# Token norms and forget-gate transposes moved from TensorE to VectorE block transposes and small DMAs

A Trainium2 kernel in Tile, reviewed for correctness before it was run.

## The reference

~~~python
import jax, jax.numpy as jnp
from jax import lax
import numpy as np
D_MODEL = 2048
BATCH = 1
SEQ = 256
DEPTH = 2
A_WIDTH = D_MODEL // 2
A_HEADS = 8
A_HEAD_DIM = A_WIDTH // A_HEADS
GMLP_CHUNK = 128
B_WIDTH = D_MODEL // 2
B_HEAD_DIM = 128
B_HEADS = B_WIDTH // B_HEAD_DIM
HGRN_CHUNK = 64
C_HEAD_DIM = 128
C_HEADS = D_MODEL // C_HEAD_DIM
ATTN_BLOCK = 128
FFN_HIDDEN = ((8 * D_MODEL // 3 + 255) // 256) * 256
CONV_WIDTH = 3
RMS_EPS = 1e-6
N_AB = (DEPTH + 1) // 2
N_C = DEPTH // 2
AB_IN = 2 * A_WIDTH + 4 * B_WIDTH
C_IN = 4 * D_MODEL + C_HEADS
kernel_name = "hybrid_gmlp_hgrn2_fox_convffn"
def rms_norm(x, gain):
    xf = x.astype(jnp.float32)
    y = xf * lax.rsqrt(jnp.mean(xf * xf, axis=-1, keepdims=True) + RMS_EPS)
    return (y * gain.astype(jnp.float32)).astype(x.dtype)
def hgrn2(q, f_logit, i, g, lower_bound, o_gain):
    bsz, seq, _ = q.shape
    dt = q.dtype
    f32 = jnp.float32
    shp = (bsz, seq, B_HEADS, B_HEAD_DIM)
    fl = f_logit.astype(f32).reshape(shp)
    lb = lower_bound.astype(f32).reshape(B_HEADS, B_HEAD_DIM)
    log_f = jnp.logaddexp(jnp.log(lb), jnp.log1p(-lb) + jax.nn.log_sigmoid(fl))
    k = (1.0 - lb) * jax.nn.sigmoid(-fl)
    nc = seq // HGRN_CHUNK
    def chunks(t):
        return t.reshape(bsz, nc, HGRN_CHUNK, B_HEADS, -1).transpose(1, 0, 3, 2, 4)
    qc = chunks(q.astype(f32).reshape(shp))
    kc = chunks(k)
    vc = chunks(i.astype(f32).reshape(shp))
    lfc = chunks(log_f)
    mask = jnp.tril(jnp.ones((HGRN_CHUNK, HGRN_CHUNK), dtype=bool))
    def step(state, xs):
        q_c, k_c, v_c, lf_c = xs
        G = jnp.cumsum(lf_c, axis=2)
        o_inter = jnp.einsum('bhtk,bhkv->bhtv', q_c * jnp.exp(G), state)
        diff = G[:, :, :, None, :] - G[:, :, None, :, :]
        decay = jnp.exp(jnp.where(mask[:, :, None], diff, -jnp.inf))
        scores = jnp.einsum('bhtk,bhtsk,bhsk->bhts', q_c, decay, k_c)
        o_intra = jnp.einsum('bhts,bhsv->bhtv', scores, v_c)
        G_end = G[:, :, -1:, :]
        new_state = (jnp.exp(G_end[:, :, 0, :])[..., None] * state
                     + jnp.einsum('bhsk,bhsv->bhkv', k_c * jnp.exp(G_end - G), v_c))
        return new_state, o_inter + o_intra
    s0 = jnp.zeros((bsz, B_HEADS, B_HEAD_DIM, B_HEAD_DIM), f32)
    _, o = lax.scan(step, s0, (qc, kc, vc, lfc))
    o = o.transpose(1, 0, 3, 2, 4).reshape(shp)
    o = rms_norm(o, o_gain) * jax.nn.silu(g.astype(f32).reshape(shp))
    return o.reshape(bsz, seq, B_WIDTH).astype(dt)
def mixer_ab(h, w_in, sp_w, sp_b, v_gain, lower_bound, o_gain, w_out):
    bsz, seq, _ = h.shape
    cuts = [A_WIDTH, 2 * A_WIDTH, 2 * A_WIDTH + B_WIDTH,
            2 * A_WIDTH + 2 * B_WIDTH, 2 * A_WIDTH + 3 * B_WIDTH]
    u, v, q, f, i, g = jnp.split(h @ w_in, cuts, axis=-1)
    u = jax.nn.gelu(u, approximate=False)
    v = jax.nn.gelu(v, approximate=False)
    v = rms_norm(v.reshape(bsz, seq, A_HEADS, A_HEAD_DIM), v_gain.reshape(A_HEADS, A_HEAD_DIM))
    v = v.reshape(bsz, seq // GMLP_CHUNK, GMLP_CHUNK, A_HEADS, A_HEAD_DIM)
    w_causal = sp_w * jnp.tril(jnp.ones((GMLP_CHUNK, GMLP_CHUNK), sp_w.dtype))
    mixed = jnp.einsum('hts,bcshd->bcthd', w_causal, v) + sp_b.T[:, :, None]
    y_a = u * mixed.reshape(bsz, seq, A_WIDTH)
    y_b = hgrn2(q, f, i, g, lower_bound, o_gain)
    return jnp.concatenate([y_a, y_b], axis=-1) @ w_out
def mixer_c(h, w_in, b_f, q_gain, k_gain, w_out):
    bsz, seq, _ = h.shape
    shp = (bsz, seq, C_HEADS, C_HEAD_DIM)
    q, k, v, g, f = jnp.split(h @ w_in, [D_MODEL, 2 * D_MODEL, 3 * D_MODEL, 4 * D_MODEL], axis=-1)
    q = rms_norm(q.reshape(shp), q_gain)
    k = rms_norm(k.reshape(shp), k_gain)
    v = v.reshape(shp)
    log_f = jax.nn.log_sigmoid(f.astype(jnp.float32) + b_f.astype(jnp.float32))
    c = jnp.cumsum(log_f, axis=1).transpose(0, 2, 1)
    scale = C_HEAD_DIM ** -0.5
    outs = []
    for blk in range(seq // ATTN_BLOCK):
        lo, hi = blk * ATTN_BLOCK, (blk + 1) * ATTN_BLOCK
        s = jnp.einsum('bthd,bshd->bhts', q[:, lo:hi], k[:, :hi]).astype(jnp.float32) * scale
        s = s + c[:, :, lo:hi, None] - c[:, :, None, :hi]
        causal = (lo + jnp.arange(ATTN_BLOCK))[:, None] >= jnp.arange(hi)[None, :]
        p = jax.nn.softmax(jnp.where(causal, s, -jnp.inf), axis=-1).astype(v.dtype)
        outs.append(jnp.einsum('bhts,bshd->bthd', p, v[:, :hi]))
    o = jnp.concatenate(outs, axis=1).reshape(bsz, seq, D_MODEL) * jax.nn.sigmoid(g)
    return o @ w_out
def conv_ffn(h, w_up, conv_w, conv_b, w_down):
    seq = h.shape[1]
    z = h @ w_up
    zp = jnp.pad(z, ((0, 0), (CONV_WIDTH - 1, 0), (0, 0)))
    z = sum(conv_w[j] * zp[:, j:j + seq] for j in range(CONV_WIDTH)) + conv_b
    a, b = jnp.split(z, 2, axis=-1)
    return (jax.nn.silu(a) * b) @ w_down
def setup_inputs(seed: int = 0) -> dict:
    key = jax.random.key(seed)
    ks = jax.random.split(key, 20)
    f32 = jnp.float32
    def dense(k, shape, fan_in):
        return jax.random.normal(k, shape, f32) * (fan_in ** -0.5)
    def gain(k, shape):
        return 1.0 + 0.02 * jax.random.normal(k, shape, f32)
    def small(k, shape, s=0.02):
        return s * jax.random.normal(k, shape, f32)
    return {
        "x": jax.random.normal(ks[0], (BATCH, SEQ, D_MODEL), f32),
        "mix_norm": gain(ks[1], (DEPTH, D_MODEL)),
        "ab_w_in": dense(ks[2], (N_AB, D_MODEL, AB_IN), D_MODEL),
        "ab_sp_w": dense(ks[3], (N_AB, A_HEADS, GMLP_CHUNK, GMLP_CHUNK), GMLP_CHUNK),
        "ab_sp_b": small(ks[4], (N_AB, A_HEADS, GMLP_CHUNK)),
        "ab_v_norm": gain(ks[5], (N_AB, A_WIDTH)),
        "hgrn_gamma": small(ks[6], (DEPTH + 1, B_WIDTH)),
        "hgrn_o_norm": gain(ks[7], (N_AB, B_HEAD_DIM)),
        "ab_w_out": dense(ks[8], (N_AB, A_WIDTH + B_WIDTH, D_MODEL), A_WIDTH + B_WIDTH),
        "c_w_in": dense(ks[9], (N_C, D_MODEL, C_IN), D_MODEL),
        "c_b_f": small(ks[10], (N_C, C_HEADS), 0.1),
        "c_q_norm": gain(ks[11], (N_C, C_HEAD_DIM)),
        "c_k_norm": gain(ks[12], (N_C, C_HEAD_DIM)),
        "c_w_out": dense(ks[13], (N_C, D_MODEL, D_MODEL), D_MODEL),
        "ffn_norm": gain(ks[14], (DEPTH, D_MODEL)),
        "ffn_w_up": dense(ks[15], (DEPTH, D_MODEL, 2 * FFN_HIDDEN), D_MODEL),
        "ffn_conv_w": dense(ks[16], (DEPTH, CONV_WIDTH, 2 * FFN_HIDDEN), CONV_WIDTH),
        "ffn_conv_b": small(ks[17], (DEPTH, 2 * FFN_HIDDEN)),
        "ffn_w_down": dense(ks[18], (DEPTH, FFN_HIDDEN, D_MODEL), FFN_HIDDEN),
    }
def reference(x, mix_norm, ab_w_in, ab_sp_w, ab_sp_b, ab_v_norm, hgrn_gamma, hgrn_o_norm,
              ab_w_out, c_w_in, c_b_f, c_q_norm, c_k_norm, c_w_out, ffn_norm, ffn_w_up,
              ffn_conv_w, ffn_conv_b, ffn_w_down):
    lb_table = jnp.cumsum(jax.nn.softmax(hgrn_gamma.astype(jnp.float32), axis=0), axis=0)
    for l in range(DEPTH):
        j = l // 2
        h = rms_norm(x, mix_norm[l])
        if l % 2 == 0:
            h = mixer_ab(h, ab_w_in[j], ab_sp_w[j], ab_sp_b[j], ab_v_norm[j],
                         lb_table[l], hgrn_o_norm[j], ab_w_out[j])
        else:
            h = mixer_c(h, c_w_in[j], c_b_f[j], c_q_norm[j], c_k_norm[j], c_w_out[j])
        x = x + h
        h = rms_norm(x, ffn_norm[l])
        x = x + conv_ffn(h, ffn_w_up[l], ffn_conv_w[l], ffn_conv_b[l], ffn_w_down[l])
    return x
_drawn_inputs = setup_inputs
def setup_inputs(seed=0):
    import zlib
    import numpy as np
    out = dict(_drawn_inputs(seed))
    spreads = {}
    factors = {'ab_sp_b': 5.729,
     'ab_v_norm': 7.688,
     'hgrn_gamma': 8.0,
     'hgrn_o_norm': 5.718,
     'c_b_f': 5.06,
     'c_q_norm': 8.0,
     'c_k_norm': 8.0,
     'ffn_norm': 2.862,
     'ffn_conv_b': 3.042}
    for name, (base, spread) in spreads.items():
        noise = np.random.default_rng([zlib.crc32(name.encode()), seed]).standard_normal(out[name].shape)
        drawn = base * np.exp(spread * noise) if base else spread * noise
        out[name] = __import__('jax').numpy.asarray(drawn.astype(out[name].dtype))
    for name, factor in factors.items():
        out[name] = (out[name] * factor).astype(out[name].dtype)
    return out
~~~

## The kernel before

This version passed the check below.

Parts that the change does not touch are left out, as marked.

~~~python
import math
from contextlib import ExitStack
import concourse.bass as bass
import concourse.tile as tile
from concourse import mybir
from concourse._compat import with_exitstack
F32 = mybir.dt.float32
F32R = mybir.dt.float32r
BF16 = mybir.dt.bfloat16
AF = mybir.ActivationFunctionType
ALU = mybir.AluOpType
AX = mybir.AxisListType
P = 128
HP = P // 2
S = 256
D = 2048
KT = D // P
NH = 8
CH = 16
HID = 5632
HT = HID // P
STEPS = ((3, 1), (3, 1), (3, 2), (2, 0))
BLK = 32
LAG = 6
LAST = 7
WAIT = 2
JOIN = 12
HALF = 8
EPS = 1e-6
WARM = 8
TWO = 4
HOLD = {6: "hold", 8: "late"}
HALVED = 8
AHEAD = {4: 4, 6: 6}
PAUSE = (0, 1, 3, 5, 8, 11, 14)
BEHIND = {6: 8, 8: 12}
LANE = 64
LEVELS = (64, 32, 16, 8, 4, 2, 1)
NL = len(LEVELS)
MCOLS = 2 * (NL + 1) * P
C_MIX, C_FFN, C_GAM = 0, 32, 64
C_ON, C_VN, C_QN, C_KN, C_BF = 88, 89, 97, 98, 99
C_CW = 100
C_CB = C_CW + 2 * 3 * 2 * HT
NPP = C_CB + 2 * 2 * HT
K_ID, K_TRI, K_CM, K_REV = 0, 128, 256, 384
NK = K_REV + P
LNEXP = "natural_log_exp_and_others"
TABLE = {AF.Ln: LNEXP, AF.Exp: LNEXP, AF.Sigmoid: "sigmoid_and_others",
         AF.Gelu: "gelu_and_others", AF.Silu: "silu_and_others"}
@with_exitstack
def tile_trunk(ctx: ExitStack, tc: tile.TileContext, x, pp_d, cst_d, mlev_d, msk_d,
               w_v, w_f, w_g, w_i, w_q, w_u, w_abo, w_cf, w_cqkv, w_cg, w_co, w_up, w_dn, spw_d, spb_d, out):
    nc = tc.nc
    V, SC, PE = nc.vector, nc.scalar, nc.tensor
    cp = ctx.enter_context(tc.tile_pool(name="cp", bufs=1))
    wp = ctx.enter_context(tc.tile_pool(name="wp", bufs=4))
    apool = ctx.enter_context(tc.tile_pool(name="ap", bufs=KT))
    tp = ctx.enter_context(tc.tile_pool(name="tp", bufs=2))
    pm = ctx.enter_context(tc.tile_pool(name="pm", bufs=4, space=bass.MemoryType.PSUM))
    count = [0]
    def nm(base):
        count[0] += 1
        return f"{base}_{count[0]}"
    xT = []
    xload = []
    for c0, n in ((0, 1), (1, 1), (2, 1), (3, 1), (4, 2), (6, 2), (8, 4), (12, 4)):
        t = cp.tile([P, n, S], F32, tag=f"x{c0}", name=f"x{c0}")
        xload.append((t, c0, n))
        xT += [t[:, i] for i in range(n)]
    fetch = {c0: (t, x[:, c0:c0 + n, :]) for t, c0, n in xload}
    pp = cp.tile([P, -(-NPP // LANE) * LANE], F32, tag="pp", name="pp")
    cst = cp.tile([P, NK], F32, tag="cst", name="cst")
    ones = cp.tile([P, P], F32, tag="ones", name="ones")
    one1 = cp.tile([P, LANE], F32, tag="one1", name="one1")[:, 0:1]
    first_dma = nc.sync.dma_start(*fetch[0])
    SC.dma_start(pp[:, 0:C_FFN], pp_d[:, 0:C_FFN])
    V.memset(ones, 1.0)
    V.memset(one1, 1.0)
    ident = cst[:, K_ID:K_ID + P]
    order = mybir.DependencyInfo(mybir.DependencyClass.NoSync, mybir.DependencyReason.DATA)
    epoch = {"set": None, "load": None, "ops": []}
    def act(out_, in_, func, **kw):
        name = TABLE.get(func)
        if name is not None and name != epoch["set"]:
            ld = SC.preload_act_table_set(name)
            for o in epoch["ops"]:
                tc.add_manual_dep(ld.ins, o.ins.name, order, reason="table order")
            epoch.update(set=name, load=ld, ops=[ld])
        r = SC.activation(out_, in_, func, **kw)
        if name is not None:
            tc.add_manual_dep(r.ins, epoch["load"].ins.name, order, reason="table order")
            epoch["ops"].append(r)
        return r
    def view(ap, off, *dims):
        return bass.AP(ap.tensor, ap.offset + off, [list(ap.ap[0])] + [list(d) for d in dims])
    def turned(ap):
        return view(ap, 0, (1, 2), (2, P))
    def bank(tag="px"):
        n = nm(tag)
        return small["pool"].tile([P, 512], F32, tag=tag, name=n, bufs=small[tag])
    small = {}
    def small_banks(stack, **tags):
        small.update(pool=stack.enter_context(tc.tile_pool(name=nm("px"), bufs=1, space=bass.MemoryType.PSUM)), **tags)
# ... lines 105 to 124 left out
    def behind(r, what):
        if what in deep:
            tc.add_manual_dep(r.ins, deep[what].ins.name, order, reason="behind what was handed over")
        return r
    def act_in(*args, **kw):
        return behind(act(*args, **kw), "act")
    def copy_in(*args, **kw):
        return behind(SC.activation(*args, **kw), "act")
    def sum_in(*args):
        return behind(V.tensor_tensor(*args), "sub")
    def mm_in(*args, **kw):
        return behind(PE.matmul(*args, **kw), "main")
    def turn_in(*args):
        return behind(PE.transpose(*args), "main")
    warm = pm.tile([P, 512], F32, tag="pm", name="warm")
    for i in range(WARM):
# ... lines 141 to 145 left out
    def in_order(r, key="dma"):
        if key in deep:
            tc.add_manual_dep(r.ins, deep[key].ins.name, order, reason="queue order")
        deep[key] = r
        return r
    def weights(src, n, rows=None, single=None):
# ... lines 152 to 156 left out
        w = pool.tile([P, n], F32, tag="w", name=nm("w"), bufs=nw)
        wh = pool.tile([P, n], F32R, tag="wh", name=nm("wh"), bufs=ns)
        wl = pool.tile([P, n], F32R, tag="wl", name=nm("wl"), bufs=ns)
# ... lines 160 to 183 left out
    def project(wsrc, acts, chunks=(8, 8), k0=0, run=2, narrow=False):
        ps = pm.tile([P, 512], F32, tag="pm", name=nm("pm"))
# ... lines 186 to 207 left out
        return ps
    def project_tok(wsrc, norm, feed=False, ps=None, part=(0, KT)):
        ps = ps or banks_for()
        k, c = part[0], 2
# ... lines 212 to 240 left out
    def project_two(w2, norm):
        both = [banks_for() for _ in w2]
        for k in range(0, TWO, 2):
            ts = []
            for _ in w2:
                deep["turn"] += 1
                ts.append([wp.tile([P, 1024], dt, tag=tag, name=nm(tag), bufs=n)
# ... lines 248 to 272 left out
    def banks_for():
        return [pm.tile([P, 512], F32, tag="pm", name=nm("pm")) for _ in range(2)]
    def project_four(w4, acts, n, k0=0, shift=0, ps=None, part=None):
        ps = ps or banks_for()
        for k in range(*(part or (0, n)), 2):
# ... lines 278 to 289 left out
    def project_pair(wa, wb, acts, shift=0):
        pa, pb = banks_for(), banks_for()
        for w4, ps, part in ((wa, pa, (0, JOIN)), (wb, pb, (0, HALF)), (wa, pa, (JOIN, KT)), (wb, pb, (HALF, KT))):
            project_four(w4, acts, KT, shift=shift, ps=ps, part=part)
            if part[1] == KT:
                yield ps
    def output(w, acts, shift=0):
        yield from project_pair(w[0:4], w[4:8], acts, shift)
        for q in (2, 3):
            yield project_four(w[4 * q:4 * q + 4], acts, KT, shift=shift)
    def transposed(src, tmp, dst, queues=None):
        for T in range(2):
            V.transpose(tmp.rearrange("p (b m i t) -> p b m i t", b=4, m=4, t=2)[:, :, :, :, T],
                        src(T).rearrange("p (m b j) -> p b m j", m=4, b=4))
        n = 2 * BLK
        for a in range(4):
            for b in range(4):
                qs = queues or (nc.gpsimd, nc.gpsimd, nc.gpsimd, nc.sync)
                qs[(a + b) % len(qs)].dma_start(dst[BLK * b:BLK * (b + 1), :, a * n:(a + 1) * n],
                                  tmp[BLK * a:BLK * (a + 1), b * 4 * n:(b + 1) * 4 * n]
                                  .rearrange("p (m r) -> p m r", m=4))
    def split(dst, src, gain=None, eng=SC, turn=False):
        if turn:
            h, lo = (dst[:, i * S:(i + 1) * S].rearrange("p (t n) -> p t n", t=2) for i in range(2))
            src = turned(src)
            r = SC.activation(h, src, AF.Copy, scale=1.0 if gain is None else gain)
            if gain is None:
                V.tensor_tensor(lo, src, h.bitcast(F32), ALU.subtract)
            else:
                V.scalar_tensor_tensor(lo, src, gain, h.bitcast(F32), ALU.mult, ALU.subtract)
            return r
        elif gain is None:
            SC.activation(dst[:, 0:S], src, AF.Copy)
            V.tensor_tensor(dst[:, S:2 * S], src, dst[:, 0:S].bitcast(F32), ALU.subtract)
        else:
            if eng is SC:
                r = SC.activation(dst[:, 0:S], src, AF.Copy, scale=gain)
            else:
                r = V.tensor_scalar(dst[:, 0:S], src, gain, None, ALU.mult)
            V.scalar_tensor_tensor(dst[:, S:2 * S], src, gain, dst[:, 0:S].bitcast(F32),
                                   ALU.mult, ALU.subtract)
            return r
    def rsq(dst, src, n):
        tag = "sq" if dst.shape[-1] == S else "rm"
        cols = dst.shape[-1] if dst.shape[-1] == S else LANE // math.prod(dst.shape[1:-1])
        m, t = (tp.tile(list(dst.shape[:-1]) + [max(cols, dst.shape[-1])], F32, tag=tag, name=nm(n_))
                [..., 0:dst.shape[-1]] for n_ in ("rm", "rt"))
        V.tensor_scalar(m, src, 1.0 / n, EPS, ALU.mult, ALU.add)
        act(dst, m, AF.Ln)
        act(dst, dst, AF.Exp, scale=-0.5)
        V.scalar_tensor_tensor(t, dst, -0.5, dst, ALU.mult, ALU.mult)
        V.tensor_tensor(t, t, m, ALU.mult)
        V.scalar_tensor_tensor(dst, t, 1.5, dst, ALU.add, ALU.mult)
    def sumsq(dst, src, sq):
        V.tensor_tensor(sq, src, src, ALU.mult)
        V.tensor_reduce(dst, sq.rearrange("p (h d) -> p h d", d=P), AX.X, ALU.add)
    class Norm:
        def __init__(self, col, turn=False):
            self.col = col
            self.turn = turn
            self.Rt = None
            self.a = [None] * KT
            self.acc = cp.tile([P, S], F32, tag="acc", name=nm("acc"), bufs=2)
            self.n = 0
        def feed_split(self, k, eng=SC):
            a = apool.tile([P, 512], F32R, tag="a", name=nm("a"), bufs=KT)
            r = split(a, xT[k], pp[:, self.col + k:self.col + k + 1], eng, self.turn)
            self.a[k] = a
            return r
        def feed_square(self, k, eng=None):
            if self.n == 0:
                r = SC.activation(self.acc, xT[k], AF.Square)
            else:
                sq = tp.tile([P, S], F32, tag="sq", name=nm("sq"))
                r = SC.activation(sq, xT[k], AF.Square)
            if "mm" not in deep:
                tc.add_manual_dep(r.ins, deep["hold"].ins.name, order, reason="not before")
            if self.n:
                (eng or V).tensor_tensor(self.acc, self.acc, sq, ALU.add)
            self.n += 1
        def feed(self, k):
            behind(self.feed_split(k), "act")
            self.feed_square(k)
        def finish_tok(self):
            p2 = bank()
            for T in range(2):
                lhs = self.acc[:, T * P:(T + 1) * P] if not self.turn else view(self.acc, T, (2, P))
                r = PE.matmul(p2[:, 2 * T:2 * T + 2], lhs, ones[:, 0:2], start=True, stop=True)
                if "mm" in deep:
                    tc.add_manual_dep(r.ins, deep["mm"].ins.name, order, reason="not before")
                yield
            Rt = cp.tile([P, LANE], F32, tag="Rt", name=nm("Rt"), bufs=2)[:, 0:2]
            rsq(Rt, p2[:, 0:4].rearrange("p (t two) -> p t two", two=2)[:, :, 0], D)
            self.Rt = Rt
    def add_four(q, ps, z, tmp, dst, nxt):
        for T in range(2):
            SC.activation(z[:, T], ps[T], AF.Copy)
        transposed(lambda T: z[:, T], tmp, dst)
        def rest():
            for i in range(4):
                m = 4 * q + i
                sum_in(xT[m], xT[m], dst[:, i], ALU.add)
                nxt.feed(m)
                if q < 3 or i % 2:
                    yield
            if q == 3:
                for _ in range(WAIT):
                    yield
                yield from nxt.finish_tok()
        after(LAST if q == 3 else LAG + 2 if q < 2 else LAG, rest())
    def mixer_ab(norm):
        es = ExitStack()
        hp = es.enter_context(tc.tile_pool(name="hp", bufs=1))
        small_banks(es, px=2, levels=2)
        level = [bank("levels") for _ in range(2)]
        dp = es.enter_context(tc.tile_pool(name="da", bufs=1, space=bass.MemoryType.DRAM))
        def big(n, dtype=F32):
            return hp.tile([P, 1024], dtype, tag="big", name=nm(n), bufs=NH)
        room = []
        def quad(n):
            if not room:
# ... lines 411 to 413 left out
        def keep(n):
            return hp.tile([P, S], F32, tag="keep", name=nm(n), bufs=2 * NH)
        gv = []
        def finish():
            for k in range(KT):
                norm.feed_square(k)
                if k in PAUSE:
                    yield
            yield from norm.finish_tok()
            for T in range(2):
                act(gv[0][:, T], gv[0][:, T], AF.Gelu, scale=norm.Rt[:, T:T + 1])
        both = project_two(w_v, norm)
        for g in range(2):
            if g == 0:
                project_tok(w_v[0], norm, feed=True, ps=both[0], part=(TWO, HALVED))
                queue.append(finish())
            ps = project_tok(w_v[g], norm, feed=g == 0, ps=both[g], part=(TWO if g else HALVED, KT))
            v = hp.tile([P, 2, 512], F32, tag="tok", name=nm("gv"), bufs=2)
            gv.append(v)
# ... lines 433 to 435 left out
            else:
                drain()
                Rt = norm.Rt
                for T in range(2):
                    act(v[:, T], ps[T], AF.Gelu, scale=Rt[:, T:T + 1])
        A = norm.a
        def fetch_late(*args):
            r = SC.dma_start(*args)
            tc.add_manual_dep(r.ins, deep["late"].ins.name, order, reason="queue order")
        fetch_late(cst, cst_d)
        fetch_late(pp[:, C_FFN:C_CW], pp_d[:, C_FFN:C_CW])
        wt = [hp.tile([P, 1024], F32, tag="QK", name=nm("wt"), bufs=2).rearrange("p (h c) -> p h c", h=NH)
              for _ in range(2)]
        fetch_late(wt[0], spw_d)
        fetch_late(wt[1], spb_d.partition_broadcast(P))
        fetch_late(pp[:, C_CW:NPP], pp_d[:, C_CW:NPP])
        msk = hp.tile([P, NL - 1, HP], BF16, tag="msk", name="msk")
        tri = hp.tile([P, 2, HP], F32, tag="tri", name="tri")
        eye = hp.tile([P, HP], F32, tag="eye", name="eye")
        sts = [hp.tile([P, 2, P], F32, tag=f"st{i}", name=f"st{i}") for i in range(4)]
        kst = hp.tile([P, NL * P], F32, tag="E", name="kst", bufs=2)
        fetch_late(kst, msk_d)
        ss = hp.tile([P, LANE], F32, tag="ss", name="ss")
        def values():
            full = kst.rearrange("p (l c) -> p l c", l=NL)
            for g in range(2):
                k = slice(g * HP, (g + 1) * HP)
                behind(V.tensor_copy(msk[k], full[k, 1:, k]), "sub")
            sum_in(eye, ident[:, 0:HP], ident[:, HP:P], ALU.add)
            yield
            behind(V.memset(tri, 0.0), "sub")
            for li in range(1, NL):
                n = LEVELS[li]
                part = view(tri[:, 1], 0, (2 * n, 32 // n), (n - HP, 2), (1, n))
                V.tensor_tensor(part, part, msk[:, li - 1].rearrange("p (b two n) -> p b two n", two=2, n=n), ALU.add)
            yield
            for st in sts:
                behind(V.memset(st, 0.0), "sub")
            yield
            sum_in(wt[0], wt[0], cst[:, K_TRI:K_TRI + P].unsqueeze(1).to_broadcast([P, NH, P]), ALU.mult)
            yield
            for g in range(2):
                for T in range(2):
                    i = (2 * g + T) * 4
                    j = hp.tile([P, 512], F32, tag="smk", name=nm("junk"), bufs=1)
# ... lines 481 to 509 left out
        gm = hp.tile([P, LANE], F32, tag="gm", name="gm")
# ... lines 511 to 525 left out
        od = dp.tile([NH, P], F32, tag="od", name="od")
        orow = hp.tile([P, NH * P], F32, tag="orow", name="orow")
        ot = hp.tile([P, LANE], F32, tag="ot", name="ot")
# ... lines 529 to 532 left out
        dgc = hp.tile([P, LANE], F32, tag="dgc", name="dgc")[:, 0:2 * NH].rearrange("p (h t) -> p h t", t=2)
        def turn(w4, late=False, use=None):
# ... lines 535 to 540 left out
            t = hp.tile([P, 1024], F32, tag="QK", name=nm("turn"), bufs=2) if late else big("turn")
            t = t.rearrange("p (m t) -> p m t", m=4)
            transposed(lambda T: z[:, T], hp.tile([P, 1024], F32, tag="tmp", name=nm("tmp"), bufs=1), t)
# ... lines 544 to 564 left out
        def hgrn(h):
# ... lines 566 to 569 left out
            dg = hp.tile([P, 2, HP], F32, tag="dg", name=nm("dg"), bufs=4)
# ... lines 571 to 574 left out
            E = hp.tile([P, NL, 2, P], F32, tag="E", name=nm("E"), bufs=2)
            tot, off = l, 0
            tots = hp.tile([P, S + P], F32, tag="tot", name=nm("tot"), bufs=1)
# ... lines 578 to 614 left out
            s128 = hp.tile([P, 2, P], F32, tag="s128", name=nm("s128"), bufs=2)
# ... lines 616 to 619 left out
            smk = hp.tile([P, NL - 1, HP], F32, tag="smk", name=nm("smk"), bufs=1)
            V.tensor_tensor(smk, level[i][:, HP:NL * HP].rearrange("p (l c) -> p l c", l=NL - 1), msk, ALU.mult)
            own = hp.tile([P, HP], F32, tag="own", name=nm("own"))
# ... lines 623 to 642 left out
            so = hp.tile([P, LANE], F32, tag="so", name=nm("so"), bufs=2)[:, 0:2]
# ... lines 644 to 660 left out
        def of_keys(j):
            def use(z):
                k = keys[0] = hp.tile([P, 2, 512], F32, tag="kt", name=nm("kt"))
# ... lines 664 to 676 left out
        for j in range(2):
# ... lines 678 to 680 left out
            itok = hp.tile([P, 2, 512], F32, tag="tok", name=nm("itok"), bufs=2)
# ... lines 682 to 684 left out
        def gated(j, ps):
# ... lines 686 to 691 left out
            t = hp.tile([P, 1024], F32, tag="QK", name=nm("turn"), bufs=2).rearrange("p (m t) -> p m t", m=4)
            transposed(lambda T: z[:, T * 512:(T + 1) * 512],
                       hp.tile([P, 1024], F32, tag="tmp", name=nm("tmp"), bufs=1), t)
# ... lines 695 to 697 left out
            for i in range(4):
                y = yB[8 + 4 * j + i] = quad("yb")
                hi, lo = (y[:, c * S:(c + 1) * S].rearrange("p (t u n) -> p t u n", t=2, u=2) for c in range(2))
                copy_in(hi, view(t[:, i], 0, (2, 2), (1, 2), (4, P // 2)), AF.Copy, scale=gain)
                for u in range(2):
                    V.scalar_tensor_tensor(lo[:, :, u], view(t[:, i], u, (2, 2), (4, P // 2)), gain,
                                           hi[:, :, u].bitcast(F32), ALU.mult, ALU.subtract)
                if i % 2:
                    yield
        def spatial(j, z):
# ... lines 708 to 712 left out
            for i in range(4):
# ... lines 714 to 716 left out
                yB[b] = quad("ya")
                split(yB[b], mg[b], turn=True)
                yield
                yield
        for j in range(2):
            after(LAG, spatial(j, turn(w_u[4 * j:4 * j + 4], late=True)))
        for j in range(2):
            start(gated(j, project_four(w_g[4 * j:4 * j + 4], A, KT)))
        nxt = Norm(C_FFN, turn=True)
        for q, ps in enumerate(output(w_abo, yB, NH)):
            z = hp.tile([P, 2, 512], F32, tag="tok", name=nm("zo"), bufs=2)
            tmp = hp.tile([P, 1024], F32, tag="E", name=nm("tmp"), bufs=2)
            dst = hp.tile([P, 1024], F32, tag="QK", name=nm("turn"), bufs=2)
            dst = dst.rearrange("p (m t) -> p m t", m=4)
            add_four(q, ps, z, tmp, dst, nxt)
        es.close()
        return nxt
    def mixer_c(norm):
        es = ExitStack()
        hp = es.enter_context(tc.tile_pool(name="cpool", bufs=1))
        raw = es.enter_context(tc.tile_pool(name="raw", bufs=1))
        dp = es.enter_context(tc.tile_pool(name="dp", bufs=1, space=bass.MemoryType.DRAM))
        A = norm.a
        pa, pb, n = [bank() for _ in range(2)], banks_for(), CH + 512
        def keys_gate(part):
            for k in range(*part):
                if k % 2 == 0:
                    tick()
                if k % 2 == 0:
                    kg = raw.tile([P, 2, n], F32, tag="kg", name=nm("w"), bufs=3)
                w = kg[:, k % 2]
                wh = wp.tile([P, n], F32R, tag="wh", name=nm("wh"), bufs=3)
                wl = wp.tile([P, n], F32R, tag="wl", name=nm("wl"), bufs=3)
                nc.gpsimd.dma_start(w[:, 0:CH], w_cf[:, k * P:k * P + CH])
                nc.sync.dma_start(w[:, CH:n], w_cqkv[CH // 4][:, k * 512:(k + 1) * 512])
                deep["act"] = SC.activation(wh, w, AF.Copy)
                deep["sub"] = V.tensor_tensor(wl, w, wh.bitcast(F32), ALU.subtract)
                a = norm.a[k]
                for T in range(2):
                    ah, al = a[:, T * P:(T + 1) * P], a[:, S + T * P:S + (T + 1) * P]
                    for j, (a_, t) in enumerate(((ah, wh), (ah, wl), (al, wh))):
                        begin, end = k + j == 0, k == KT - 1 and j == 2
                        PE.matmul(pa[T][:, 0:CH + S], a_, t[:, 0:CH + S], start=begin, stop=end)
                        deep["main"] = PE.matmul(pb[T][:, 0:S], a_, t[:, CH + S:n], start=begin, stop=end)
        first = banks_for()
        for part, other in (((0, JOIN), (0, HALF)), ((JOIN, KT), (HALF, KT))):
            project_tok(w_cqkv[0], norm, ps=first, part=part)
            keys_gate(other)
        drain()
        depth[0] = 1
        Rt = norm.Rt
        yB = []
        gq = hp.tile([P, LANE], F32, tag="gq", name="gq")[:, 0:1]
        V.tensor_scalar(gq, pp[:, C_QN:C_QN + 1], float(P) ** -0.5, None, ALU.mult)
        ct = hp.tile([P, 2, 2 * CH], F32, tag="ct", name="ct")[..., 0:CH]
        cb = hp.tile([P, CH * S], F32, tag="big", name="cb").rearrange("p (h s) -> p h s", s=S)
        def rows(to, of):
            behind(V.memset(to[:, 0, 0:1], 0.0), "sub")
            nc.gpsimd.dma_start(to, of)
            yield
        def forget():
            fs = [hp.tile([P, 6 * P], F32, tag="tP", name=nm("f"), bufs=2) for _ in range(2)]
            f, fa, fc, on = (fs[i // 2][0:CH, i % 2 * S:(i % 2 + 1) * S] for i in range(4))
            ft = hp.tile([P, 2, LANE], F32, tag="ft", name="ft")
            V.memset(on, 1.0)
            for T in range(2):
                SC.activation(ft[:, T, 0:CH], pa[T][:, 0:CH], AF.Copy, scale=Rt[:, T:T + 1])
            yield
            yield
            ps = bank()
            for T in range(2):
                turn_in(ps[0:CH, T * P:(T + 1) * P], ft[:, T, 0:CH], ident)
            behind(V.tensor_scalar(f, ps[0:CH, 0:S], pp[0:CH, C_BF:C_BF + 1], None, ALU.add), "sub")
            yield
            copy_in(fa, f, AF.Abs)
            act(fa, fa, AF.Exp, scale=-1.0)
            act(fa, fa, AF.Ln, bias=one1[0:CH])
            yield
            V.scalar_tensor_tensor(f, f, 0.0, fa, ALU.min, ALU.subtract)
            V.tensor_tensor_scan(fc, on, f, 0.0, ALU.mult, ALU.add)
            cd = dp.tile([CH, S], F32, tag="cd", name="cd")
            nc.gpsimd.dma_start(cd, fc)
            for g in range(4):
                c = slice(4 * g, 4 * g + 4)
                after(5 + 8 * g, rows(cb[:, c], cd[c].partition_broadcast(P)))
            yield
            ps = bank()
            for T in range(2):
                turn_in(ps[:, T * CH:(T + 1) * CH], fc[:, T * P:(T + 1) * P], ident[0:CH, 0:CH])
            V.tensor_copy(ct, ps[:, 0:2 * CH].rearrange("p (t c) -> p t c", t=2))
        left = [CH]
        os_ = []
        done = [0] * (CH // 4)
        def attend(h0, q, k, v, o):
            pair = range(h0, h0 + 2)
            while ready[0] < 2 * (h0 // 4 + 1):
                yield
            qks = []
            for h in pair:
                qk = hp.tile([P, 2, S], F32, tag="qk", name=nm("qk"), bufs=2)
                for j, (t, g) in enumerate(((q, gq), (k, pp[:, C_KN:C_KN + 1]))):
                    copy_in(qk[:, j].rearrange("p (t n) -> p t n", t=2), turned(t[:, h % 4]), AF.Copy, scale=g)
                qks.append(qk)
            yield
            scs = []
            for h, qk in zip(pair, qks):
                sp = bank()
                mm_in(sp[:, 0:P], qk[:, 0, 0:P], qk[:, 1, 0:P], start=True, stop=True)
                mm_in(sp[:, P:3 * P], qk[:, 0, P:S], qk[:, 1], start=True, stop=True)
                sc = hp.tile([P, 3, P], F32, tag="sc", name=nm("sc"), bufs=3)
                scf = sc.rearrange("p a b -> p (a b)")
                V.scalar_tensor_tensor(scf[:, 0:P], sp[:, 0:P], ct[:, 0, h:h + 1], cb[:, h, 0:P],
                                       ALU.add, ALU.subtract)
                V.scalar_tensor_tensor(scf[:, P:3 * P], sp[:, P:3 * P], ct[:, 1, h:h + 1], cb[:, h],
                                       ALU.add, ALU.subtract)
                V.tensor_tensor(sc[:, 0::2], sc[:, 0::2], cst[:, K_CM:K_CM + P].unsqueeze(1)
                                .to_broadcast([P, 2, P]), ALU.add)
                mxs = hp.tile([P, LANE], F32, tag="mxs", name=nm("mxs"), bufs=2)[:, 0:2]
                sms = hp.tile([P, LANE], F32, tag="sms", name=nm("sms"), bufs=4)[:, 0:2]
                parts = ((0, P), (P, 3 * P))
                for T, (a, b) in enumerate(parts):
                    V.tensor_reduce(mxs[:, T:T + 1], scf[:, a:b], AX.X, ALU.max, negate=True)
                for T, (a, b) in enumerate(parts):
                    act(scf[:, a:b], scf[:, a:b], AF.Exp, bias=mxs[:, T:T + 1], accum_out=sms[:, T:T + 1])
# ... lines 841 to 847 left out
            yield
            n = 6 * BLK
            tP = hp.tile([P, 6 * P], F32, tag="tP", name=nm("tP"), bufs=2)
            pt = raw.tile([P, 2, CH + 512], F32, tag="kg", name=nm("pt"), bufs=3)
# ... lines 852 to 855 left out
            for a in range(4):
                for b in range(4):
                    qs = (nc.gpsimd, nc.gpsimd, nc.gpsimd, nc.sync)
                    qs[(a + b) % 4].dma_start(pt[BLK * b:BLK * (b + 1), a * n:(a + 1) * n],
                                              tP[BLK * a:BLK * (a + 1), b * n:(b + 1) * n])
            def values():
                for i, h in enumerate(pair):
                    op = bank()
                    v0, v1 = (v[:, T, h % 4 * P:(h % 4 + 1) * P] for T in range(2))
                    mm_in(op[:, 0:S], v0, view(pt, 3 * i * BLK, (BLK, 2), (n, 4), (1, BLK)),
                          start=True, stop=False, skip_group_check=True)
                    PE.matmul(op[:, P:S], v1, view(pt, (3 * i + 2) * BLK, (n, 4), (1, BLK)),
                              start=False, stop=True, skip_group_check=True)
                    SC.activation(o[:, h % 4], op[:, 0:S], AF.Copy)
# ... lines 870 to 872 left out
        def piece(tag, bufs):
            return hp.tile([P, 1024], F32, tag=tag, name=nm(tag), bufs=bufs).rearrange("p (t c) -> p t c", t=2)
# ... lines 875 to 879 left out
        def turn(z, t):
            ss = hp.tile([P, 2, LANE // 2], F32, tag="ss", name=nm("ss"), bufs=2)[..., 0:4]
            for T in range(2):
                s = hp.tile([P, 512], F32, tag="junk", name=nm("junk"), bufs=1)
# ... lines 884 to 919 left out
        def gate(q, z, open_):
# ... lines 921 to 939 left out
            def high(i):
                if not room:
                    tag, n = ("big", 8) if not yB else ("o", 2)
                    w = hp.tile([P, n * 512], F32R, tag=tag, name=nm("yc"), bufs=1 if n > 2 else CH // 4)
# ... lines 944 to 974 left out
        for q, ps in enumerate(output(w_co, yB)):
            add_four(q, ps, piece("z", 2), flat(piece("tmp", 2)), heads(piece("turn", 4)), nxt)
        es.close()
        return nxt
    def ffn(l, norm, last):
        es = ExitStack()
        hp = es.enter_context(tc.tile_pool(name="fp", bufs=1))
        deep.update(pool=es.enter_context(tc.tile_pool(name="fw", bufs=1)), turn=0)
        A = norm.a
        depth[0] = 4
        nxt = None if last else Norm(C_MIX + KT)
        def room():
            return (hp.tile([P, 1024], F32, tag="tmp", name=nm("tmp"), bufs=1),
                    hp.tile([P, 4, S], F32, tag="zt", name=nm("zt"), bufs=2))
        def four(j0, ps=None, lag=LAG):
            ps = ps or project_four(w_up[l, j0:j0 + 4], A, KT)
            tmp, zt = room()
            def empty():
                while norm.Rt is None:
                    yield
                z = [hp.tile([P, 512], F32, tag="z", name=nm("z"), bufs=2) for _ in range(2)]
                for T in range(2):
                    SC.activation(z[T], ps[T], AF.Copy, scale=norm.Rt[:, T:T + 1])
                transposed(lambda T: z[T], tmp, zt, (nc.sync, nc.gpsimd))
                for _ in range(lag):
                    yield
            return zt, empty()
        def conv(z, j, half):
            def w(i):
                c = C_CW + (l * 3 + i) * 2 * HT + j
                return pp[:, c:c + 1]
            cb = C_CB + l * 2 * HT + j
            c = hp.tile([P, S], F32, tag="conv", name=nm("conv"), bufs=6)
            copy_in(c, z, AF.Identity, bias=pp[:, cb:cb + 1], scale=w(2))
            V.scalar_tensor_tensor(c[:, 1:], z[:, :S - 1], w(1), c[:, 1:], ALU.mult, ALU.add)
            V.scalar_tensor_tensor(c[:, 2:], z[:, :S - 2], w(0), c[:, 2:], ALU.mult, ALU.add)
            return c
        def up(j0, lag):
# ... lines 1013 to 1015 left out
            def gate():
                yield from ea
                for i in range(4):
                    a = conv(za[:, i], j0 + i, 0)
# ... lines 1020 to 1024 left out
            def fill():
                yield from eb
                for i in range(4):
                    b = conv(zb[:, i], HT + j0 + i, 1)
                    V.tensor_tensor(b, b, ca[i], ALU.mult)
                    t = hp.tile([P, 512], F32R, tag="hid", name=nm("hid"), bufs=20)
                    split(t, b, turn=True)
                    hid.append(t)
                    yield
            start(fill())
        y = hp.tile([P, 2, D], F32, tag="y", name=nm("y"))
        def add_y(q, finish):
            tmp, zt = room()
            end = last and finish and q == 2
            transposed(lambda T: y[:, T, q * 512:(q + 1) * 512], tmp, zt,
                       (nc.sync, SC, nc.gpsimd) if end else (nc.sync, nc.gpsimd))
            def rest():
                for i in range(4):
                    m = 4 * q + i
                    r = sum_in(xT[m], xT[m], zt[:, i], ALU.add)
                    if end:
                        deep["early"] = r
                        tc.add_manual_dep(r.ins, deep["sum"].ins.name, order, reason="after an earlier sum")
                    if finish:
                        finish_x(m)
                    if (q < 3 or i % 2) and not end:
                        yield
                if q == 3 and not last:
                    for _ in range(WAIT):
                        yield
                    yield from nxt.finish_tok()
            after(2 if end else LAST if q == 3 else LAG, rest())
        def finish_x(m):
            if not last:
                nxt.feed(m)
            elif m == 7:
                SC.dma_start(out[:, 6:8, :], xload[5][0])
            elif m in (9, 11):
                SC.dma_start(out[:, m - 1:m + 1, :], xload[6][0][:, m - 9:m - 7])
            elif m < 4:
                nc.sync.dma_start(out[:, m, :], xT[m])
            elif m == 5:
                nc.sync.dma_start(out[:, 4:6, :], xload[4][0])
# ... lines 1068 to 1073 left out
        def down(k0, hid, first, final):
            n = len(hid)
            for q in range(4):
                if last and final and q == 3:
                    for m in range(4 * q, KT):
# ... lines 1079 to 1081 left out
                        if not end:
                            t = tp.tile([P, S], F32, tag="ev", name=nm("ev"), bufs=3)
                            SC.activation(t.rearrange("p (n t) -> p n t", t=2),
                                          view(ps, S, (1, P), (P, 2)), AF.Copy)
                            V.tensor_tensor(xT[m], xT[m], t, ALU.add)
                        r = V.tensor_tensor(x2, x2, view(ps, 0, (1, P), (P, 2)), ALU.add)
                        if end:
                            tc.add_manual_dep(r.ins, deep["early"].ins.name, order, reason="last")
# ... lines 1090 to 1093 left out
                for T in range(2):
# ... lines 1095 to 1097 left out
                    else:
                        V.tensor_tensor(d, d, ps[T], ALU.add)
                if final:
                    add_y(q, True)
# ... lines 1102 to 1116 left out
        es.close()
        return nxt
    norm = mixer_ab(Norm(C_MIX))
    small_banks(ctx, px=4)
    norm = ffn(0, norm, False)
    norm = mixer_c(norm)
# ... lines 1123 to 1143 left out
def kernel(**inputs):
# ... lines 1145 to 1162 left out
    cst, mlev, msk = _constants(np)
    def ab(part):
        c = "uvqfig".index(part) * (D // 2)
        return a["ab_w_in"][0][:, c:c + D // 2]
# ... lines 1167 to 1184 left out
    for name, v in arrays.items():
        v = np.ascontiguousarray(v)
        feed[f"in_{name}"] = v
        args.append(nc.dram_tensor(f"in_{name}", v.shape, F32, kind="ExternalInput").ap())
    args.append(nc.dram_tensor("out", (P, KT, S), F32, kind="ExternalOutput").ap())
# ... lines 1190 to 1194 left out
~~~

## The change

The change takes small cross-partition work off TensorE. The sum of squares per token is formed by a 32x32 VectorE transpose, a reduce, a bounce through a small DRAM tile and a second reduce (`finish_moved`), in place of a matmul with ones. In `mixer_c`, the forget-gate logits and their cumulative sums are turned by VectorE block transposes plus small DMAs, in place of PE transposes through PSUM banks. This leaves the matmul stream unbroken and frees PSUM banks.

~~~diff
--- before.py
+++ after.py
@@ -56,8 +56,9 @@
     cp = ctx.enter_context(tc.tile_pool(name="cp", bufs=1))
     wp = ctx.enter_context(tc.tile_pool(name="wp", bufs=4))
     apool = ctx.enter_context(tc.tile_pool(name="ap", bufs=KT))
     tp = ctx.enter_context(tc.tile_pool(name="tp", bufs=2))
+    drams = ctx.enter_context(tc.tile_pool(name="drams", bufs=1, space=bass.MemoryType.DRAM))
     pm = ctx.enter_context(tc.tile_pool(name="pm", bufs=4, space=bass.MemoryType.PSUM))
     count = [0]
     def nm(base):
         count[0] += 1
@@ -369,8 +370,30 @@
             self.n += 1
         def feed(self, k):
             behind(self.feed_split(k), "act")
             self.feed_square(k)
+        def finish_moved(self):
+            at = tp.tile([P, S], F32, tag="sq", name=nm("at"))
+            if self.turn:
+                src = view(self.acc, 0, (1, 2), (2 * BLK, 4), (2, BLK))
+            else:
+                src = self.acc.rearrange("p (t b j) -> p t b j", t=2, b=4)
+            V.transpose(at.rearrange("p (t b i) -> p t b i", t=2, b=4), src)
+            part = cp.tile([P, LANE], F32, tag="part", name=nm("part"))
+            behind(V.tensor_reduce(part[:, 0:8].rearrange("p (b t) -> p t b", t=2),
+                                   at.rearrange("p (t b i) -> p t b i", t=2, b=4), AX.X, ALU.add), "sub")
+            far = drams.tile([P, 8], F32, tag="far", name=nm("far"))
+            nc.gpsimd.dma_start(far, part[:, 0:8])
+            near = part[:, 8:16].rearrange("p (a t) -> p a t", t=2)
+            for b in range(4):
+                nc.gpsimd.dma_start(near[BLK * b:BLK * (b + 1)],
+                                    far[:, 2 * b:2 * b + 2].rearrange("(a j) t -> j a t", a=4))
+            for _ in range(WAIT + 2):
+                yield
+            Rt = cp.tile([P, LANE], F32, tag="Rt", name=nm("Rt"), bufs=2)[:, 0:4]
+            behind(V.tensor_reduce(Rt[:, 2:4], near.rearrange("p a t -> p t a"), AX.X, ALU.add), "sub")
+            rsq(Rt[:, 0:2], Rt[:, 2:4], D)
+            self.Rt = Rt[:, 0:2]
         def finish_tok(self):
             p2 = bank()
             for T in range(2):
                 lhs = self.acc[:, T * P:(T + 1) * P] if not self.turn else view(self.acc, T, (2, P))
@@ -392,11 +415,9 @@
                 nxt.feed(m)
                 if q < 3 or i % 2:
                     yield
             if q == 3:
-                for _ in range(WAIT):
-                    yield
-                yield from nxt.finish_tok()
+                yield from nxt.finish_moved()
         after(LAST if q == 3 else LAG + 2 if q < 2 else LAG, rest())
     def mixer_ab(norm):
         es = ExitStack()
         hp = es.enter_context(tc.tile_pool(name="hp", bufs=1))
@@ -776,18 +797,21 @@
             yield
         def forget():
             fs = [hp.tile([P, 6 * P], F32, tag="tP", name=nm("f"), bufs=2) for _ in range(2)]
             f, fa, fc, on = (fs[i // 2][0:CH, i % 2 * S:(i % 2 + 1) * S] for i in range(4))
-            ft = hp.tile([P, 2, LANE], F32, tag="ft", name="ft")
+            ft = hp.tile([P, 4, BLK], F32, tag="ft", name="ft")
             V.memset(on, 1.0)
+            V.memset(ft, 0.0)
             for T in range(2):
                 SC.activation(ft[:, T, 0:CH], pa[T][:, 0:CH], AF.Copy, scale=Rt[:, T:T + 1])
             yield
-            yield
-            ps = bank()
-            for T in range(2):
-                turn_in(ps[0:CH, T * P:(T + 1) * P], ft[:, T, 0:CH], ident)
-            behind(V.tensor_scalar(f, ps[0:CH, 0:S], pp[0:CH, C_BF:C_BF + 1], None, ALU.add), "sub")
+            behind(V.transpose(ft[:, 2:4], ft[:, 0:2]), "sub")
+            for a in range(4):
+                nc.gpsimd.dma_start(f.rearrange("c (t a i) -> c t a i", t=2, a=4)[:, :, a],
+                                    ft[BLK * a:BLK * a + CH, 2:4])
+            for _ in range(4):
+                yield
+            behind(V.tensor_scalar(f, f, pp[0:CH, C_BF:C_BF + 1], None, ALU.add), "sub")
             yield
             copy_in(fa, f, AF.Abs)
             act(fa, fa, AF.Exp, scale=-1.0)
             act(fa, fa, AF.Ln, bias=one1[0:CH])
@@ -799,12 +823,13 @@
             for g in range(4):
                 c = slice(4 * g, 4 * g + 4)
                 after(5 + 8 * g, rows(cb[:, c], cd[c].partition_broadcast(P)))
             yield
-            ps = bank()
-            for T in range(2):
-                turn_in(ps[:, T * CH:(T + 1) * CH], fc[:, T * P:(T + 1) * P], ident[0:CH, 0:CH])
-            V.tensor_copy(ct, ps[:, 0:2 * CH].rearrange("p (t c) -> p t c", t=2))
+            rest = [t[0:BLK, 2 * S:3 * S] for t in fs]
+            V.transpose(rest[0], fs[1][0:BLK, 0:S])
+            for a in range(4):
+                nc.gpsimd.dma_start(ct[BLK * a:BLK * (a + 1)],
+                                    rest[0].rearrange("i (t a c) -> i t a c", t=2, a=4)[:, :, a, 0:CH])
         left = [CH]
         os_ = []
         done = [0] * (CH // 4)
         def attend(h0, q, k, v, o):
@@ -1049,11 +1074,9 @@
                         finish_x(m)
                     if (q < 3 or i % 2) and not end:
                         yield
                 if q == 3 and not last:
-                    for _ in range(WAIT):
-                        yield
-                    yield from nxt.finish_tok()
+                    yield from nxt.finish_moved()
             after(2 if end else LAST if q == 3 else LAG, rest())
         def finish_x(m):
             if not last:
                 nxt.feed(m)
~~~

## The check

The check is the build for the chip, then a run in the instruction-level simulator with its race detector on. The run must end, and the outputs must be finite and agree with the reference within bounds. The ways it can end:

A. it passes
B. a data race: two accesses to the same memory (SBUF, PSUM or DRAM) that nothing orders, a PSUM bank conflict among them
C. a semaphore race: a wait that different increments can meet, or an increment or clear that is not ordered with a wait and can change what the wait sees
D. deadlock or hang: instructions wait on each other for ever, whether the build finds the cycle, the simulator stops, or the run times out
E. NaN or inf turns up in an output or on the way
F. wrong values: finite, but they differ from the reference by more than the check allows
G. a read of memory that was never written or still holds another tile's data, or an access out of bounds
H. the build refuses the kernel: no space, an operand or instruction that the hardware rules do not allow, or a check of the builder such as low-precision accumulation
I. the chip stops the program with an error

## The review, before the run

**Reduction layout in `finish_moved`.** With `turn`, `view(self.acc, 0, (1, 2), (2 * BLK, 4), (2, BLK))` reads column t + 64b + 2j. That is token n = 32b + j of half t, the same order as `view(self.acc, T, (2, P))` in `finish_tok`.
- After the block transpose, `at[32a+j, t, b, i]` is `acc[32a+i]` of that token. The reduce over i stores the partial at `part[32a+j, 2b+t]`.
- `far[:, 2 * b:2 * b + 2].rearrange("(a j) t -> j a t", a=4)` has shape [32, 4, 2] and lands in `near[32b+j, a, t]`. The reduce over a gives the full sum for token 32b+j. The layout is correct.

**Initialisation and ordering in `finish_moved`.** `part[:, 0:8]` and `far` are fully written. The four loads cover all 128 partitions of `part[:, 8:16]`. `Rt[:, 2:4]` is written before `rsq` reads it.
- Tile orders the DRAM write and the reads of `far`, as it already does for `cd`. With `bufs=1`, later norms wait for the previous `part`.
- `drams`, `cp` and `tp` outlive `es.close()`, so the generator may finish in the next layer.
- The step count is unchanged: two waits plus two yields before, `WAIT + 2` = 4 now. `while norm.Rt is None` still ends.
- `behind(..., "sub")` points only to an earlier VectorE instruction, so the edge by itself makes no cycle. `at` takes one of the two `sq` slots and releases it after the reduce.

**Logits in `forget`.** `ft` is now [P, 4, 32], still 512 bytes. `V.memset(ft, 0.0)` covers columns 16 to 31, which the two activations do not write, so `V.transpose(ft[:, 2:4], ft[:, 0:2])` reads only initialised bytes.
- Output row 32a+c, slot 2+t, column i is logit c of token 32a+i. The DMA places it at `f[c, 128t+32a+i]`, as the PE transpose did.

**Cumulative sums in `forget`.** This is the place that deserves the least trust. `f`, `fa`, `fc` and `on` are all cut with `[0:CH]`, so they occupy partitions 0 to 15 only. `fc` is `fs[1][0:16, 0:256]` and `on` is `fs[1][0:16, 256:512]`. Nothing else writes `fs[1]`.
- The new line `V.transpose(rest[0], fs[1][0:BLK, 0:S])` reads partitions 0 to 31. The region `fs[1][16:32, 0:256]`, 16 partitions of 1 KiB each, has no writer in this tile's life.
- The `ft` path has a memset for its padding; this path has none.
- The padding becomes columns c = 16..31 of each transposed block, and the DMA takes only `0:CH`. The numbers in `ct` would be right, but the instruction itself reads the unwritten bytes.
- `cpool` opens after the pools of `ffn(0)` close, so those bytes most likely still belong to an FFN tile on all 128 partitions. Otherwise they still belong to a tile of `mixer_ab` or are NaN fill. A simulator that refuses stale reads stops here.
- The old code was safe because `turn_in(..., fc[:, T * P:(T + 1) * P], ident[0:CH, 0:CH])` read 16 partitions only.

**Destination of that transpose.** `rest[0]` is `fs[0][0:32, 512:768]`, inside the 768-column tile and disjoint from `f` and `fa`. The ct DMA has shape [32, 2, 16] on both sides and the index is correct.

**Timing in `forget`.** `ct` is now traced after 8 yields instead of 5, and the `rows` fills of `cb` start 3 ticks later. If `attend` were traced first, it would read unwritten `ct` or `cb`. The following projections probably cover 3 ticks, but the code that starts `attend` is not shown.

**Space and operands.** `part` adds 256 bytes per partition to `cp`; the exact margin cannot be computed from what is shown. PSUM use falls. The transposes take 32-multiple shapes at aligned partitions, the one in `finish_moved` in the same [P, x, y, 32] form that `transposed` already builds.

**Numerics.** The sums stay in fp32, and the transposes and DMAs are exact.

Chances: A 10%, B 2%, C 1%, D 3%, E 4%, F 3%, G 70%, H 6%, I 1%.

Forecast: G

## The result

The version read memory that it had not written, or went out of bounds.

~~~text
RuntimeError: Attempt to read data for sbuf tensor f_1880_10506 (id: 1768) accessed memory that's potentially conflicting with
  - hid_1580_8842 (line 1055, id: 1488)
~~~

## The repair

A later version passed the same check. Against the failing version:

~~~diff
--- before.py
+++ after.py
@@ -795,18 +795,19 @@
             behind(V.memset(to[:, 0, 0:1], 0.0), "sub")
             nc.gpsimd.dma_start(to, of)
             yield
         def forget():
             fs = [hp.tile([P, 6 * P], F32, tag="tP", name=nm("f"), bufs=2) for _ in range(2)]
             f, fa, fc, on = (fs[i // 2][0:CH, i % 2 * S:(i % 2 + 1) * S] for i in range(4))
             ft = hp.tile([P, 4, BLK], F32, tag="ft", name="ft")
             V.memset(on, 1.0)
             V.memset(ft, 0.0)
+            V.memset(fs[1][0:BLK, 0:S], 0.0)
             for T in range(2):
                 SC.activation(ft[:, T, 0:CH], pa[T][:, 0:CH], AF.Copy, scale=Rt[:, T:T + 1])
             yield
             behind(V.transpose(ft[:, 2:4], ft[:, 0:2]), "sub")
             for a in range(4):
                 nc.gpsimd.dma_start(f.rearrange("c (t a i) -> c t a i", t=2, a=4)[:, :, a],
                                     ft[BLK * a:BLK * a + CH, 2:4])
             for _ in range(4):
                 yield
~~~

## Why

The fault is one new line in `forget`: `V.transpose(rest[0], fs[1][0:BLK, 0:S])`. Its source spans 32 partitions of the tile `fs[1]`.

The writers of that tile cover only half of them. The line `f, fa, fc, on = (fs[i // 2][0:CH, i % 2 * S:(i % 2 + 1) * S] for i in range(4))` cuts every view at `CH` = 16 partitions. `fc` is index 2, so it is `fs[1][0:16, 0:256]`, and the scan fills it. `on` is index 3, so it is `fs[1][0:16, 256:512]`, and a memset fills it. No line writes `fs[1][16:32, 0:256]`, which is 16 partitions of 1 KiB each. The transpose reads all of it.

The memory beneath was used earlier. `fs` comes from `cpool`, opened in `mixer_c` after `ffn(0, norm, False)` has closed its pools. One of those held `t = hp.tile([P, 512], F32R, tag="hid", name=nm("hid"), bufs=20)`, whose tiles cover all 128 partitions. The new tile took over the space, but partitions 16 to 31 of these columns were never overwritten. They therefore still counted as `hid_1580_8842`, the tile the message names beside the one being read, `f_1880_10506`.

Both `fs` tiles carry the name base `f`, so the name alone does not say which was read. The code does. The reads of `fs[0]` printed here stay within rows and columns already written, and the repair initialises `fs[1]`.

The previous version had no such read. It passed `fc[:, T * P:(T + 1) * P]` with `ident[0:CH, 0:CH]` to the PE transpose, and those operands have 16 partitions. The 32-by-32 block form of the VectorE transpose forces the wider source.

The repair is the single line `V.memset(fs[1][0:BLK, 0:S], 0.0)`, traced before the scan. It covers exactly the 32 by 256 region that the transpose reads. The scan then overwrites rows 0 to 15, and rows 16 to 31 stay zero. Tile tracks the overlapping writes and the later read, so the order is memset, scan, transpose.

This is a cure and not a silenced check: every byte the instruction reads now has a writer in the life of its tile. The zeros do not reach a result. They become columns 16 to 31 of each transposed block, and the DMA into `ct` takes only `[:, :, a, 0:CH]`.

The repair touches nothing else, and the repaired version passed. So `finish_moved`, its DRAM bounce, the `ft` transpose, the `f` DMAs and the changed number of yields were not causes and satisfy the check as written. `V.memset(ft, 0.0)` was already present and protects the other transpose in the same way.

The evidence does not show which FFN group the named `hid` tile belonged to. It also does not show whether the change gained any time.

## On a chip

By the code, the stale bytes would reach no output: rows 16 to 31 turn into columns 16 to 31 of each block, and the DMA into `ct` takes only columns `0:CH`, so leftover bits would be moved and dropped. This rests on the code and on the 32x32 block form of the VectorE transpose that the Trainium skill's page "VectorE: DVE Perf Modes" states; no run on a chip is shown.

## The review in hindsight

The review was right. The deciding step was to compare the partition extent of the source `fs[1][0:BLK, 0:S]` with the extent of its writers, both cut at `0:CH`, and to find `fs[1][16:32, 0:256]` without a writer. It set this against the `ft` path, which had its memset, and against the old `turn_in`, which read 16 partitions.

It also kept the unused result apart from the read itself: it noted that `ct` would be right and still forecast G. Its guess that the bytes "most likely still belong to an FFN tile" is what the message reports.

It left open whether `attend` could be traced before `ct` and `cb` were filled, because the code that starts it is left out above. The passing repair, which keeps the same number of yields, closes that doubt for this check.

## What to carry to other kernels

When a transpose moves from TensorE to the 32x32 block transpose of VectorE, operands that had fewer than 32 partitions or columns must be widened, so list who writes the padding of each one. Padding that a VectorE transpose reads and that is later discarded still has to be written, because the simulator here judged the read and not the use. When one of two sibling paths has a memset for its padding, check that the other has one too.
